# A change to a kernel

A Trainium2 kernel in raw Bass. Each change is traced through the code before it is run; then its result is given, and at the end why.

## The inputs

From the reference program:

~~~python
D_MODEL = 1024
BATCH = 1
SEQ = 2048
DEPTH = 1
DEC_BATCH = 8
DEC_SEQ = 4
PAST_LEN = 2048
PAGE_SIZE = 128
HEAD_DIM = 64
N_ATTN_HEADS = 8
ATTN_WIDTH = N_ATTN_HEADS * HEAD_DIM
CONV_WIDTH = D_MODEL - ATTN_WIDTH
CONV_KERNEL = 31
CONV_HIST = CONV_KERNEL - 1
IN_WIDTH = 3 * ATTN_WIDTH + 2 * CONV_WIDTH
DILATED_PATTERNS = ((128, 1), (512, 4), (2048, 16))
WINDOW_MAX = max(w for w, _ in DILATED_PATTERNS)
NUM_BUCKETS = 32
MAX_DISTANCE = WINDOW_MAX
D_FF = 4 * D_MODEL
N_MOD = 6
EPS = 1e-6
kernel_name = "hybrid_dilated_attn_conformer_conv_step"
_drawn_inputs = setup_inputs
def setup_inputs(seed: int = 0) -> dict:
    key = jax.random.key(seed)
    ks = jax.random.split(key, 24)
    f32 = jnp.float32
    winc = min(WINDOW_MAX, PAST_LEN)
    nrm = lambda k, shape, s: s * jax.random.normal(k, shape, f32)
    return {
        "x_prompt": nrm(ks[0], (BATCH, SEQ, D_MODEL), 1.0),
        "x_sample": nrm(ks[1], (DEC_BATCH, DEC_SEQ, D_MODEL), 1.0),
        "cache_k": nrm(ks[2], (DEPTH, DEC_BATCH, winc, N_ATTN_HEADS, HEAD_DIM), 1.0),
        "cache_v": nrm(ks[3], (DEPTH, DEC_BATCH, winc, N_ATTN_HEADS, HEAD_DIM), 1.0),
        "state_conv": nrm(ks[4], (DEPTH, DEC_BATCH, CONV_HIST, CONV_WIDTH), 0.5),
        "c_prompt": nrm(ks[5], (BATCH, D_MODEL), 1.0),
        "c_sample": nrm(ks[6], (DEC_BATCH, D_MODEL), 1.0),
        "rel_bias": nrm(ks[7], (NUM_BUCKETS, N_ATTN_HEADS), 0.5),
        "norm1_g": 1.0 + nrm(ks[8], (DEPTH, D_MODEL), 0.02),
        "norm2_g": 1.0 + nrm(ks[9], (DEPTH, D_MODEL), 0.02),
        "w_ada": nrm(ks[10], (DEPTH, D_MODEL, N_MOD * D_MODEL), 0.5 * D_MODEL ** -0.5),
        "b_ada": nrm(ks[11], (DEPTH, N_MOD * D_MODEL), 0.02),
        "w_in": nrm(ks[12], (DEPTH, D_MODEL, IN_WIDTH), D_MODEL ** -0.5),
        "q_norm_g": 1.0 + nrm(ks[13], (DEPTH, HEAD_DIM), 0.02),
        "k_norm_g": 1.0 + nrm(ks[14], (DEPTH, HEAD_DIM), 0.02),
        "conv_dw": nrm(ks[15], (DEPTH, CONV_KERNEL, CONV_WIDTH), CONV_KERNEL ** -0.5),
        "conv_dw_b": nrm(ks[16], (DEPTH, CONV_WIDTH), 0.02),
        "conv_ln_g": 1.0 + nrm(ks[17], (DEPTH, CONV_WIDTH), 0.02),
        "conv_ln_b": nrm(ks[18], (DEPTH, CONV_WIDTH), 0.02),
        "w_pw2": nrm(ks[19], (DEPTH, CONV_WIDTH, CONV_WIDTH), CONV_WIDTH ** -0.5),
        "w_o": nrm(ks[20], (DEPTH, D_MODEL, D_MODEL), D_MODEL ** -0.5),
        "w_ff1": nrm(ks[21], (DEPTH, D_MODEL, D_FF), D_MODEL ** -0.5),
        "w_ff2": nrm(ks[22], (DEPTH, D_FF, D_MODEL), D_FF ** -0.5),
    }
def setup_inputs(seed=0):
    import zlib
    import numpy as np
    out = dict(_drawn_inputs(seed))
    spreads = {}
    factors = {'rel_bias': 4.233,
     'norm1_g': 2.864,
     'norm2_g': 6.217,
     'q_norm_g': 30.769,
     'k_norm_g': 8.587,
     'conv_dw_b': 8.0,
     'conv_ln_g': 27.521,
     'conv_ln_b': 70.684}
    for name, (base, spread) in spreads.items():
        noise = np.random.default_rng([zlib.crc32(name.encode()), seed]).standard_normal(out[name].shape)
        drawn = base * np.exp(spread * noise) if base else spread * noise
        out[name] = jnp.asarray(drawn.astype(out[name].dtype))
    for name, factor in factors.items():
        out[name] = (out[name] * factor).astype(out[name].dtype)
    return out
~~~

## The kernel

This version passes the check below. Parts that the changes do not touch are left out, as marked.

~~~python
from contextlib import ExitStack
import numpy as np
import concourse.bass as bass
from concourse import mybir
F32 = mybir.dt.float32
F32R = mybir.dt.float32r
U32 = mybir.dt.uint32
I32 = mybir.dt.int32
ALU = mybir.AluOpType
ACT = mybir.ActivationFunctionType
AX = mybir.AxisListType
P = 128
D = 1024
KT = D // P
SEQ = 2048
NT = SEQ // P
DB, DS = 8, 4
NS = DB * DS
WINC = 2048
H, DH = 8, 64
AW = H * DH
CW = 512
CC = CW // P
TAPS = 31
HIST = TAPS - 1
# ... lines 26 to 28 left out
NB = 128
PATTERNS = ((128, 1), (512, 4), (2048, 16))
BUCKETS = 32
MAXD = 2048
# ... lines 33 to 37 left out
M_SH1, M_SC1, M_SH2, M_SC2, M_G2, M_ALL = 0, 8, 16, 24, 32, 40
SKEYS = 4 * P + DS
RW = 384
# ... lines 41 to 45 left out
    scale = np.float32(np.log(MAXD / exact))
# ... lines 47 to 49 left out
    hot_p = np.zeros((BUCKETS + 1, 3, RW), np.float32)
# ... lines 51 to 59 left out
    hot_s = np.zeros((DS, BUCKETS, 3, SKEYS), np.float32)
    out_s = np.zeros((DS, 3, SKEYS), np.float32)
# ... lines 62 to 72 left out
    sel_t = np.zeros((DS, P), np.float32)
    for t in range(DS):
        sel_t[t, t::DS] = 1.0
    own_t = np.repeat(np.eye(DS, dtype=np.float32), BUCKETS, axis=0)
# ... lines 77 to 79 left out
def build(nc, I, O):
# ... lines 81 to 98 left out
    with whole:
        stage_sems = []
        def sem(name):
            stage_sems.append(nc.alloc_semaphore(name=name))
            return stage_sems[-1]
# ... lines 104 to 107 left out
        def keep(name, shape, dt=F32):
            return whole.enter_context(nc.sbuf_tensor(name, shape, dt))
        ident = keep("ident", [P, P])
        modT = keep("modT", [P, M_ALL, 9])
        vecT = keep("vecT", [P, V_ALL])
        tapT = keep("tapT", [P, TAPS * CC])
        gain1 = keep("gain1", [P, KT, 9])
        gain2 = keep("gain2", [P, KT, 9])
        rstd1 = keep("rstd1", [P, NT + 1])
        STORES = ("copied", "v_out0", "v_out1", "k_out0", "k_out1", "tail_out", "y_out0", "y_out1", "y_out2", "y_out3")
        stored = {name: whole.enter_context(nc.semaphore(name)) for name in STORES}
# ... lines 119 to 163 left out
        gluT = held.enter_context(nc.sbuf_tensor("gluT", [P, CC, HIST + SEQ], F32))
        conv = ExitStack()
        with conv:
# ... lines 167 to 170 left out
            def cv(name, shape, dt=F32):
                return conv.enter_context(nc.sbuf_tensor(name, shape, dt))
# ... lines 173 to 175 left out
            last_hi = both.enter_context(nc.sbuf_tensor("last_hi", [P, 2, KT, P], F32R))
            last_lo = both.enter_context(nc.sbuf_tensor("last_lo", [P, 2, KT, P], F32R))
# ... lines 178 to 212 left out
            front = ExitStack()
            def fr(name, shape, dt=F32):
                return front.enter_context(nc.sbuf_tensor("vu_" + name, shape, dt))
            NCOL = AW + 2 * CW
            NC = NCOL // 512
            COL0 = 2 * AW
            QC = 256
            NQ = 4 * D // QC
            w_hi = fr("w_hi", [P, KT, NCOL], F32R)
            w_lo = fr("w_lo", [P, KT, NCOL], F32R)
            x_in = fr("x_in", [P, 2, D])
            cT = fr("cT", [P, KT, 32])
            sel9 = fr("sel9", [P, 9])
# ... lines 226 to 231 stand in the diff
                def sb(name, shape, dt=F32):
                    return st.enter_context(nc.sbuf_tensor(name, shape, dt))
                def ps(name, shape, dt=F32):
                    return st.enter_context(nc.psum_tensor(name, shape, dt))
                NW = 3
                WC = 4
                SC = 387
                NTB = 3 + 4
                c_all = sb("c_all", [P, D])
                c_sb = c_all[0:9, :]
                h_full = c_all[:].rearrange("p (k t) -> p k t", k=KT)
                glu_flat = gluT[:].rearrange("p c t -> p (c t)")
# ... lines 244 to 246 left out
                vecs = sb("vecs", [V_ALL, P])
                taps = sb("taps", [TAPS * CC, P])
# ... lines 249 to 272 stand in the diff
                id_zero, id_done = sem("id_zero"), sem("id_done")
# ... lines 274 to 287 stand in the diff
                    @block.gpsimd
                    def _(pool):
                        pool.memset(ident[:], 0.0).then_inc(id_zero, 1)
                        pool.wait_ge(id_zero, 1)
                        pool.affine_select(out=ident[:], in_=ident[:], compare_op=ALU.not_equal, fill=1.0, base=0,
                                           pattern=[[-1, P]], channel_multiplier=1).then_inc(id_done, 1)
                        pool.wait_ge(tb_done, 3)
                        pool.dma_start(brow_d, biasB[:]).then_inc(tb_out, 16)
                        for g in range(3, NTB):
                            cols = table_cols(g)
                            pool.wait_ge(tb_done, g + 1)
# ... lines 299 to 303 left out
                    def _(sp):
                        sp.dma_start(c_sb[8:9, :], I["c_prompt"]).then_inc(c_in, 16)
                        sp.dma_start(c_sb[0:8, :], I["c_sample"]).then_inc(c_in, 16)
                        w_view = I["w_ada"][0].rearrange("(k p) n -> p k n", p=P)
                        def load_ada(n):
                            if n >= NW:
                                sp.wait_ge(mod_pe, n - NW + 1)
                            sp.dma_start(w_ring[n % NW], w_view[:, :, n * 512:(n + 1) * 512]).then_inc(wa_in[n % NW], 16)
                        def load_w(k):
                            if k < WS:
                                sp.wait_ge(mod_pe, 2 + k // 2)
# ... lines 315 to 326 stand in the diff
                                 (vecs[V_N2:V_N2 + 8, :], I["norm2_g"][0].rearrange("(k p) -> k p", p=P)),
                                 (vecs[V_CB:V_CB + 4, :], I["conv_dw_b"][0].rearrange("(k p) -> k p", p=P)),
                                 (vecs[V_LG:V_LG + 4, :], I["conv_ln_g"][0].rearrange("(k p) -> k p", p=P)),
                                 (vecs[V_LB:V_LB + 4, :], I["conv_ln_b"][0].rearrange("(k p) -> k p", p=P)),
# ... lines 331 to 338 stand in the diff
                        assert len(small) == SMALL
                        act.wait_ge(c_in, 32)
                        act.activation(sig_c, c_sb, ACT.Sigmoid).then_inc(sig_done, 1)
                        for dst, src in small:
                            act.dma_start(dst, src).then_inc(small_in, 16)
                        def part_copy(n):
                            act.wait_ge(mod_pe, n + 1)
                            if n >= 2:
                                act.wait_ge(sel_pe, n - 1)
                            act.activation(part0[:, n % 2], mod_ps[n % 2], ACT.Copy).then_inc(part_d, 1)
# ... lines 349 to 378 stand in the diff
                        pe.wait_ge(silu_done, 1)
                        for k in range(KT):
                            mm = pe.transpose(cT_ps[:, k * 9:(k + 1) * 9], c_sb[:, k * P:(k + 1) * P], ident[0:9, 0:9])
                        mm.then_inc(cT_pe, 1)
                        def partial(n):
                            pe.wait_ge(wa_in[n % NW], 16 * (n // NW + 1))
# ... lines 385 to 391 left out
                        def select(n):
                            pe.wait_ge(part_d, n + 1)
                            if n >= 1:
                                pe.wait_ge(sel_d, n)
                            for j in range(4):
                                o = (4 * n + j) * 9
                                mm = pe.matmul(modT_ps[:, o:o + 9], part0[:, n % 2, j * P:(j + 1) * P], sel9[:], start=True, stop=True)
                            mm.then_inc(sel_pe, 1)
                        pe.wait_ge(cT_done, 1)
                        partial(0)
                        partial(1)
# ... lines 403 to 428 stand in the diff
                        step(v.memset(ssq[:], 1.0))
                        step(v.memset(cT[:], 0.0))
                        v.wait_ge(sig_done, 1)
                        v.tensor_tensor(c_sb, c_sb, sig_c, ALU.mult).then_inc(silu_done, 1)
                        v.wait_ge(id_done, 1)
                        step(v.tensor_tensor(sel9[:], ident[:, 0:9], ident[:, 32:41], ALU.add))
                        step(v.tensor_tensor(sel9[:], sel9[:], ident[:, 64:73], ALU.add))
                        step(v.tensor_tensor(sel9[:], sel9[:], ident[:, 96:105], ALU.add))
                        v.wait_ge(cT_pe, 1)
                        v.tensor_copy(cT[:, :, 0:9], cT_ps[:, 0:KT * 9].rearrange("p (k b) -> p k b", b=9)).then_inc(cT_done, 1)
                        v.wait_ge(small_in, 16 * SMALL)
                        step(v.memset(rel33[BUCKETS:BUCKETS + 1, :], 1.0))
                        for t in range(DS):
                            ins = v.tensor_scalar(pairE[:, :, :, t], relS[:].unsqueeze(1).to_broadcast([P, 4, H]), ownT[:, t:t + 1], None, ALU.mult)
                        step(ins)
                        v.sem_inc(rel_ready, 1)
# ... lines 445 to 450 stand in the diff
                                v.tensor_copy(biasB[:, g * RW:(g + 1) * RW], tb_ps[g % 2][0:H, 0:RW]).then_inc(tb_done, 1)
                            else:
# ... lines 453 to 459 stand in the diff
                                                 vecT[:, V_BA + 4 * n:V_BA + 4 * n + 4].unsqueeze(2).to_broadcast([P, 4, 9]), ALU.add))
                            v.sem_inc(sel_d, 1)
# ... lines 462 to 484 stand in the diff
                    return st.enter_context(nc.sbuf_tensor("vu_" + name, shape, dt))
                def ps(name, shape, dt=F32):
                    return st.enter_context(nc.psum_tensor("vu_" + name, shape, dt))
                def sm(name):
                    return sem("vu_" + name)
                x_nrm = sb("x_nrm", [P, D])
                h_full = sb("h_full", [P, KT, P])
                h_hi, h_lo = last_hi, last_lo
# ... lines 493 to 495 left out
                dwp = sb("dwp", [P, CC, PIECE])
                part = sb("part", [P, QC])
# ... lines 498 to 504 stand in the diff
                sel_pe, sel_d, row_out, rep_out = sm("sel_pe"), sm("sel_done"), sm("row_out"), sm("rep_out")
                sq_done, rs_done = sm("sq_done"), sm("rs_done")
                x_ld = [sm("x_ld0"), sm("x_ld1")]
                hs_out = [sm("hs_out0"), sm("hs_out1")]
                x_nrmd, xt_pe, h_done, hi_done, lo_done = sm("x_nrm_done"), sm("xt_pe"), sm("h_done"), sm("hi_done"), sm("lo_done")
                z_pe, hv = sm("z_pe"), sm("hv")
# ... lines 511 to 513 left out
                tail_out, hist_in, hist_pe, hist_cp = stored["tail_out"], sm("hist_in"), sm("hist_pe"), sm("hist_cp")
                early_ops = [(s, j) for s in range(2) for j in range(TAPS)]
                with nc.Block() as block:
                    @block.sync
                    def _(sp):
                        def load_x(i):
                            if i >= 2:
                                sp.wait_ge(x_nrmd, i - 1)
                            src = I["x_prompt"][0, i * P:(i + 1) * P, :] if i < NT else I["x_sample"].rearrange("b t d -> (b t) d")
                            sp.dma_start(x_in[0:rows_of(i), i % 2], src).then_inc(x_ld[i % 2], 16)
# ... lines 524 to 529 left out
                        def store_h(i):
                            if i >= NT - 1:
                                return
                            sp.wait_ge(lo_done, i + 1)
                            n = rows_of(i)
                            for part, tile in ((0, h_hi), (1, h_lo)):
                                sp.dma_start(hs_d[i, part, :, :, 0:n], tile[:, i % 2, :, 0:n].bitcast(F32)).then_inc(hs_out[i % 2], 16)
                        def store_piece(s):
# ... lines 538 to 545 stand in the diff
                        for i in range(NT + 1):
                            if i + 4 <= NT:
                                load_x(i + 4)
# ... lines 549 to 594 left out
                    def _(act):
                        def square(i):
                            n = rows_of(i)
                            act.wait_ge(x_ld[i % 2], 16 * (i // 2))
                            act.activation(x_nrm[0:n], x_in[0:n, i % 2], ACT.Square, accum_out=ssq[0:n, i:i + 1]).then_inc(sq_done, 1)
                        def squares(i):
                            act.wait_ge(xt_pe, i)
                            act.wait_ge(x_nrmd, i)
                            square(i)
                            if i + 1 <= NT:
                                act.wait_ge(sq_done, i - 1)
                                square(i + 1)
                        def norm_x(i):
                            n = rows_of(i)
                            if i >= 2:
                                act.wait_ge(rs_done, i // 2)
                                act.wait_ge(sq_done, min(2 * (i // 2), NT - 1))
                            if i >= 1:
                                act.wait_ge(xt_pe, i)
                            act.activation(x_nrm[0:n], x_in[0:n, i % 2], ACT.Copy, scale=rstd1[0:n, i:i + 1]).then_inc(x_nrmd, 1)
                        def modulate(i):
                            act.wait_ge(xt_pe, i + 1)
                            if i >= 1:
                                act.wait_ge(lo_done, i)
                            for k in range(KT):
                                ins = act.activation(h_full[:, k, :], xt_ps[:, k, :], ACT.Identity,
                                                     bias=modT[:, M_SH1 + k, 8:9], scale=gain1[:, k, 8:9])
                            ins.then_inc(h_done, 1)
                        def split_hi(i):
                            n = rows_of(i)
                            act.wait_ge(h_done, i + 1)
                            if i >= 2:
# ... lines 627 to 646 stand in the diff
                            act.activation(v_sb[0:n, i % 2], z_ps[(3 * i) % 4][0:n], ACT.Copy).then_inc(v_done, 1)
                            act.wait_ge(z_pe, 3 * i + 3)
# ... lines 649 to 654 stand in the diff
                                    act.wait_ge(sel_pe, i)
                                act.activation(part[:], q_ps[:, 0:QC], ACT.Copy).then_inc(part_d, 1)
                    @block.vector
                    def _(v):
                        step = Chain(v, hv)
                        def split_lo(i):
                            n = rows_of(i)
                            v.wait_ge(hi_done, i + 1)
                            v.tensor_tensor(h_lo[:, i % 2, :, 0:n], h_full[:, :, 0:n], h_hi[:, i % 2, :, 0:n].bitcast(F32),
                                            ALU.subtract).then_inc(lo_done, 1)
# ... lines 665 to 683 left out
                        def selected(q):
# ... lines 685 to 689 left out
                            else:
                                j = 8 + 2 * q
                                v.tensor_tensor(modT[:, j:j + 2, :], q_ps[:, QC:QC + 18].rearrange("p (j b) -> p j b", b=9),
                                                vecT[:, V_BA + j + 8:V_BA + j + 10].unsqueeze(2).to_broadcast([P, 2, 9]), ALU.add).then_inc(sel_d, 1)
                        def inverse(i):
                            m = min(2, NT + 1 - i)
                            v.wait_ge(sq_done, i + m - 2)
                            step(v.tensor_scalar(rstd1[:, i:i + m], ssq[:, i:i + m], 1.0 / D, EPS, ALU.mult, ALU.add))
# ... lines 698 to 712 stand in the diff
                            v.wait_ge(gate_done, i + 1)
                            v.wait_ge(v_done, i + 1)
                            if i >= 2:
                                v.wait_ge(g_pe, i - 1)
# ... lines 717 to 722 stand in the diff
                            if i in (4, 8):
                                v.wait_ge(g_out, i)
                            mine = early_ops[2 * TAPS * (i - 4) // 12:2 * TAPS * (i - 3) // 12] if 4 <= i < NT else []
                            early(mine[:2])
                            if i < NQ:
# ... lines 728 to 739 left out
                        v.wait_ge(sel_d, NQ)
# ... lines 741 to 744 left out
                    def _(pe):
                        def turn_x(i):
                            n = rows_of(i)
                            pe.wait_ge(x_nrmd, i + 1)
                            if i >= 1:
                                pe.wait_ge(h_done, i)
# ... lines 751 to 760 stand in the diff
                                z = z_ps[g % 4][0:n, :]
                                for k in range(KT):
                                    hi, lo = h_hi[:, i % 2, k, 0:n], h_lo[:, i % 2, k, 0:n]
                                    cols = slice(c * 512, (c + 1) * 512)
                                    pe.matmul(z, hi, w_hi[:, k, cols], start=k == 0, stop=False)
                                    pe.matmul(z, hi, w_lo[:, k, cols], start=False, stop=False)
                                    mm = pe.matmul(z, lo, w_hi[:, k, cols], start=False, stop=k == KT - 1)
                                mm.then_inc(z_pe, 1)
                        def turn_glu(i):
# ... lines 770 to 776 left out
                        def partial(q):
# ... lines 778 to 785 left out
                        def select(q):
# ... lines 787 to 790 left out
                                mm = pe.matmul(q_ps[0:9, QC:2 * QC], sel9[:], part[:], start=True, stop=True)
                            else:
# ... lines 793 to 820 stand in the diff
            first = ExitStack()
            def right(name, shape):
                return first.enter_context(nc.sbuf_tensor(name, shape, F32, side="right"))
# ... lines 824 to 847 left out
            with ExitStack() as st:
                def sb(name, shape, dt=F32):
                    return st.enter_context(nc.sbuf_tensor("qk_" + name, shape, dt))
                def ps(name, shape, dt=F32):
                    return st.enter_context(nc.psum_tensor("qk_" + name, shape, dt))
                def sm(name):
                    return sem("qk_" + name)
                HB = 3
                w_hi = sb("w_hi", [P, KT, 2 * AW], F32R)
                w_lo = sb("w_lo", [P, KT, 2 * AW], F32R)
# ... lines 858 to 872 left out
                z_ps = [ps(f"z_ps{i}", [P, 512]) for i in range(6)]
# ... lines 874 to 1070 left out
            with ExitStack() as st:
                def sb(name, shape, dt=F32):
                    return st.enter_context(nc.sbuf_tensor("pa_" + name, shape, dt))
                def ps(name, shape, dt=F32):
                    return st.enter_context(nc.psum_tensor("pa_" + name, shape, dt))
# ... lines 1076 to 1078 left out
                bias = sb("bias", [P, H - 2, 3, 2 * NB])
# ... lines 1080 to 1286 left out
        with ExitStack() as st:
            def sb(name, shape, dt=F32):
                return st.enter_context(nc.sbuf_tensor("sa_" + name, shape, dt))
            def ps(name, shape, dt=F32):
                return st.enter_context(nc.psum_tensor("sa_" + name, shape, dt))
# ... lines 1292 to 1513 left out
        with ExitStack() as st:
            def sb(name, shape, dt=F32):
                return st.enter_context(nc.sbuf_tensor("mx_" + name, shape, dt))
            def ps(name, shape, dt=F32):
                return st.enter_context(nc.psum_tensor("mx_" + name, shape, dt))
# ... lines 1519 to 1531 left out
            x_in = sb("x_in", [P, 2, D])
# ... lines 1533 to 1581 left out
                    def load_x(i):
                        n = rows_of(i)
                        t = slice(i * P, i * P + n)
                        if i >= 2:
                            sp.wait_ge(S["x1_d_"], i - 1)
                        src = I["x_prompt"][0, t, :] if i < NT else I["x_sample"].rearrange("b t d -> (b t) d")
                        sp.dma_start(x_in[0:n, i % 2], src).then_inc(x_in_s[i % 2], 16)
# ... lines 1589 to 1678 left out
                    def split_w(n):
                        act.wait_ge(w_ld[n % 2], 16 * (n // 2 + 1))
                        act.activation(wo_hi[:, n], w_raw[:, n % 2], ACT.Copy).then_inc(S["w_hid"], 1)
                    def square(i):
                        n = rows_of(i)
                        act.wait_ge(S["x1_d_"], i + 1)
                        if i >= 1:
                            act.wait_ge(S["rs2_d"], i)
                            act.wait_ge(S["x1q"], i)
                        act.activation(x1_sq[0:n], x1[0:n, i % 2], ACT.Square, accum_out=rs2[0:n, 1:2]).then_inc(S["x1q"], 1)
# ... lines 1689 to 1727 left out
                    def split_w(n):
                        v.wait_ge(S["w_hid"], n + 1)
                        v.tensor_tensor(wo_lo[:, n], w_raw[:, n % 2], wo_hi[:, n].bitcast(F32), ALU.subtract).then_inc(S["w_lod"], 1)
# ... lines 1731 to 1874 left out
                    def turn_x(i):
                        n = rows_of(i)
                        pe.wait_ge(S["x1n_d"], i + 1)
                        if i >= 1:
                            pe.wait_ge(S["h2_d_"], i)
                        for k in range(KT):
                            mm = pe.transpose(h_ps[:, k, 0:n], x1n[0:n, k * P:(k + 1) * P], ident[0:n, 0:n])
                        mm.then_inc(S["h_pe"], 1)
# ... lines 1883 to 1918 left out
            def sb(name, shape, dt=F32):
                return st.enter_context(nc.sbuf_tensor("ff_" + name, shape, dt))
            def ps(name, shape, dt=F32):
                return st.enter_context(nc.psum_tensor("ff_" + name, shape, dt))
# ... lines 1923 to 1939 left out
            w_hi = sb("w_hi", [P, WR, 512], F32R)
            w_lo = sb("w_lo", [P, WR, 512], F32R)
# ... lines 1942 to 2611 left out
    arrays, ins, outs = {}, {}, {}
# ... lines 2613 to 2616 left out
        ins[name] = nc.dram_tensor(f"in_{name}_dram", a.shape, mybir.dt.from_np(a.dtype), kind="ExternalInput").ap()
# ... lines 2618 to 2622 left out
~~~

## The check

Each version is built for the chip and then run in the instruction-level simulator with its race detector on. The run must end, and the outputs must be finite and agree with the reference within bounds. A version can fail by a data race, a semaphore race, a deadlock, NaN or inf, wrong values, a read of memory that it has not written, or a refusal by the build. The simulator fills memory that was never written with NaN and refuses most reads of bytes that still belong to an earlier tile.

## Change 1, to the kernel above

~~~diff
--- before.py
+++ after.py
@@ -226,6 +226,12 @@
             ssq = fr("ssq", [P, NT + 1])
             rs_a = fr("rs_a", [P, 2])
             rs_t = fr("rs_t", [P, 2])
+            z_ps = [front.enter_context(nc.psum_tensor(f"vu_z_ps{i}", [P, 512], F32)) for i in range(4)]
+            def first_product(pe, k, c, hi, lo):
+                z, cols = z_ps[c][:], slice(c * 512, (c + 1) * 512)
+                pe.matmul(z, hi, w_hi[:, k, cols], start=k == 0, stop=False)
+                pe.matmul(z, hi, w_lo[:, k, cols], start=False, stop=False)
+                return pe.matmul(z, lo, w_hi[:, k, cols], start=False, stop=k == KT - 1)
             def q_slot(d):
                 return w_ring4[:, d % 4].rearrange("p (k c) -> p k c", k=4)
             with ExitStack() as st:
@@ -249,24 +255,22 @@
                 rel33 = sb("rel33", [BUCKETS + 1, H])
                 relS = sb("relS", [P, H])
                 ownT = sb("ownT", [P, DS])
-                selT = sb("selT", [DS, P])
                 pairE = sb("pairE", [P, 4, H, DS])
                 hotP = sb("hotP", [BUCKETS + 1, 3 * RW])
                 hotS = sb("hotS", [P, 3 * SKEYS])
-                outS = sb("outS", [DS, 3 * SKEYS])
+                outS = sb("outS", [P, 3 * SKEYS])
                 biasB = sb("biasB", [H, 3 * RW])
                 biasS = sb("biasS", [P, 2, SC])
                 part0 = gluS[:].rearrange("p c b t -> p (c b t)")[:, 0:D].rearrange("p (a c) -> p a c", a=2)
-                x_sq = part0.rearrange("p a c -> p (a c)")
-                x_nrm = x_sq
+                x_sq = c_all[:]
+                x_nrm = [c_all[:], part0.rearrange("p a c -> p (a c)")]
                 w_raw = [glu_flat[:, KT * 512:KT * 512 + NCOL], glu_flat[:, KT * 512 + NCOL:KT * 512 + 2 * NCOL],
                          dwq_flat[:, 0:NCOL], dwq_flat[:, NCOL:2 * NCOL],
                          glu_flat[:, 0:NCOL], glu_flat[:, NCOL:2 * NCOL]]
                 WS = len(w_raw)
-                sig_c = x_sq[0:9]
-                cT_ps = ps("cT_ps", [P, 512])
-                vec_ps = ps("vec_ps", [P, 512])
-                tb_ps = [ps(f"tb_ps{i}", [P, 512]) for i in range(2)]
+                sig_c = x_nrm[1][0:9]
+                cT_ps, vec_ps = z_ps[0], z_ps[1]
+                tb_ps = [z_ps[3], ps("tb_ps", [P, 512])]
                 mod_both = ps("mod_both", [P, KT, P])
                 mod_ps = [mod_both[:, 4 * i:4 * i + 4].rearrange("p k t -> p (k t)") for i in range(2)]
                 modT_ps = ps("modT_ps", [P, 512])
@@ -274,14 +278,16 @@
                 c_in, sig_done, silu_done, cT_pe, cT_done = sem("c_in"), sem("sig_done"), sem("silu_done"), sem("cT_pe"), sem("cT_done")
                 wa_in = [sem(f"wada_in{i}") for i in range(NW)]
                 w_ld = [sem(f"w_ld{i}") for i in range(WS)]
-                x_nrmd, xt_pe, h_done, hi_done = sem("x_nrm_done"), sem("xt_pe"), sem("h_done"), sem("hi_done")
+                x_nrmd, xt_pe, h_done, hi_done, lo_done = sem("x_nrm_done"), sem("xt_pe"), sem("h_done"), sem("hi_done"), sem("lo_done")
+                z_done, x_next = sem("z_done"), sem("x_next")
                 small_in, mod_pe, part_d, sel_pe, sel_d = sem("small_in"), sem("mod_pe"), sem("part_done"), sem("sel_pe"), sem("sel_done")
-                vec_pe, vec_done, x_ld, sq_done = sem("vec_pe"), sem("vec_done"), sem("x_ld"), sem("sq_done")
+                vec_pe, vec_done, sq_done = sem("vec_pe"), sem("vec_done"), sem("sq_done")
+                x_ld = [sem("x_ld0"), sem("x_ld1")]
                 w_hid, w_lod = sem("w_hi_done"), sem("w_lo_done")
-                rs_done = sem("rs_done")
+                rs_done, gain_done = sem("rs_done"), sem("gain_done")
                 rel_ready, tb_pe, tb_done, tb_out, v0 = sem("rel_ready"), sem("tb_pe"), sem("tb_done"), sem("tb_out"), sem("v0")
                 ps_out = [sem("ps_out0"), sem("ps_out1")]
-                SMALL = 17
+                SMALL = 16
                 def table_cols(g):
                     return slice((g - 3) * SC, min((g - 2) * SC, 3 * SKEYS))
                 with nc.Block() as block:
@@ -315,12 +321,19 @@
                             else:
                                 sp.wait_ge(w_lod, k - WS + 1)
                             sp.dma_start(w_raw[k % WS], I["w_in"][0, k * P:(k + 1) * P, COL0:COL0 + NCOL]).then_inc(w_ld[k % WS], 16)
-                        for n in range(WC):
+                        def load_x(i):
+                            sp.dma_start(x_in[:, i], I["x_prompt"][0, i * P:(i + 1) * P, :]).then_inc(x_ld[i], 16)
+                        for n in range(NW):
                             load_ada(n)
-                        for i in range(2):
-                            sp.dma_start(x_in[:, i], I["x_prompt"][0, i * P:(i + 1) * P, :]).then_inc(x_ld, 16)
+                        load_x(0)
+                        load_ada(NW)
+                        load_x(1)
                         for k in range(KT):
                             load_w(k)
+                        for i in range(2):
+                            sp.wait_ge(x_nrmd, i + 1)
+                            sp.dma_start(x_in[:, i], I["x_prompt"][0, (i + 2) * P:(i + 3) * P, :]).then_inc(x_next, 16)
+                        sp.wait_ge(x_next, 32)
                     @block.scalar
                     def _(act):
                         small = [(vecs[V_N1:V_N1 + 8, :], I["norm1_g"][0].rearrange("(k p) -> k p", p=P)),
@@ -331,8 +344,9 @@
                                  (vecs[V_BA:V_BA + 48, :], I["b_ada"][0].rearrange("(k p) -> k p", p=P)),
                                  (taps[:], I["conv_dw"][0].rearrange("j (k p) -> (j k) p", p=P)),
                                  (rel33[0:BUCKETS, :], I["rel_bias"]),
-                                 (hotP[:], I["hot_p"]), (hotS[:], I["hot_s"]), (outS[:], I["out_s"]),
-                                 (ownT[:], I["own_t"]), (selT[:], I["sel_t"])]
+                                 (hotP[:], I["hot_p"]), (hotS[:], I["hot_s"]),
+                                 (outS[:], bass.AP(I["out_s"].tensor, 0, [[0, P // DS], [3 * SKEYS, DS], [1, 3 * SKEYS]])),
+                                 (ownT[:], I["own_t"])]
                         for t in range(2):
                             small.append((relS[64 * t:64 * t + 32, :], I["rel_bias"]))
                             small.append((relS[64 * t + 32:64 * t + 64, :], I["rel_bias"]))
@@ -349,30 +363,52 @@
                         def split_w(k):
                             act.wait_ge(w_ld[k % WS], 16 * (k // WS + 1))
                             act.activation(w_hi[:, k], w_raw[k % WS], ACT.Copy).then_inc(w_hid, 1)
-                        for n in range(WC):
-                            part_copy(n)
-                        act.wait_ge(x_ld, 32)
-                        act.wait_ge(sel_pe, WC)
-                        act.wait_ge(v0, 1)
-                        for i in range(2):
-                            if i == 1:
+                        def square(i):
+                            act.wait_ge(x_ld[i], 16)
+                            if i == 0:
+                                act.wait_ge(cT_pe, 1)
+                                act.wait_ge(v0, 1)
+                            else:
                                 act.wait_ge(sq_done, 1)
                             act.activation(x_sq, x_in[:, i], ACT.Square, accum_out=ssq[:, i:i + 1]).then_inc(sq_done, 1)
-                        for k in range(KT):
+                        def norm_x(i):
+                            act.wait_ge(rs_done, 1)
+                            if i == 0:
+                                act.wait_ge(sq_done, 2)
+                            else:
+                                act.wait_ge(sel_pe, WC)
+                            act.activation(x_nrm[i], x_in[:, i], ACT.Copy, scale=rstd1[:, i:i + 1]).then_inc(x_nrmd, 1)
+                        def modulate(i):
+                            act.wait_ge(xt_pe, i + 1)
+                            if i == 0:
+                                act.wait_ge(gain_done, 1)
+                            else:
+                                act.wait_ge(lo_done, 1)
+                            for j in range(KT):
+                                ins = act.activation(h_full[:, j, :], mod_both[:, j, :], ACT.Identity,
+                                                     bias=modT[:, M_SH1 + j, 8:9], scale=gain1[:, j, 8:9])
+                            ins.then_inc(h_done, 1)
+                        def split_h(i):
+                            act.wait_ge(h_done, i + 1)
+                            act.activation(last_hi[:, i], h_full[:], ACT.Copy).then_inc(hi_done, 1)
+                        for n in range(3):
+                            part_copy(n)
+                        square(0)
+                        part_copy(3)
+                        square(1)
+                        norm_x(0)
+                        split_w(0)
+                        modulate(0)
+                        split_h(0)
+                        split_w(1)
+                        split_w(2)
+                        norm_x(1)
+                        split_w(3)
+                        split_w(4)
+                        modulate(1)
+                        split_h(1)
+                        for k in range(5, KT):
                             split_w(k)
-                            if k == 1:
-                                act.wait_ge(rs_done, 1)
-                                act.wait_ge(sq_done, 2)
-                                act.activation(x_nrm, x_in[:, 0], ACT.Copy, scale=rstd1[:, 0:1]).then_inc(x_nrmd, 1)
-                            if k == 2:
-                                act.wait_ge(xt_pe, 1)
-                                for j in range(KT):
-                                    ins = act.activation(h_full[:, j, :], mod_both[:, j, :], ACT.Identity,
-                                                         bias=modT[:, M_SH1 + j, 8:9], scale=gain1[:, j, 8:9])
-                                ins.then_inc(h_done, 1)
-                            if k == 3:
-                                act.wait_ge(h_done, 1)
-                                act.activation(last_hi[:, 0], h_full[:], ACT.Copy).then_inc(hi_done, 1)
                     @block.tensor
                     def _(pe):
                         pe.wait_ge(id_done, 1)
@@ -403,26 +439,47 @@
                         pe.wait_ge(small_in, 16 * SMALL)
                         pe.transpose(vec_ps[:, 0:V_ALL], vecs[:], ident[0:V_ALL, 0:V_ALL])
                         pe.transpose(vec_ps[:, 128:128 + TAPS * CC], taps[:], ident[0:TAPS * CC, 0:TAPS * CC]).then_inc(vec_pe, 1)
-                        for n in range(WC):
-                            if n >= 2:
-                                partial(n)
-                            select(n)
-                        pe.wait_ge(rel_ready, 1)
-                        for g in range(NTB):
+                        def table(g):
+                            if g == 0:
+                                pe.wait_ge(rel_ready, 1)
                             if g >= 2:
                                 pe.wait_ge(tb_done, g - 1)
                             if g < 3:
                                 pe.matmul(tb_ps[g % 2][0:H, 0:RW], rel33[:], hotP[:, g * RW:(g + 1) * RW], start=True, stop=True).then_inc(tb_pe, 1)
-                                if g == 1:
-                                    pe.wait_ge(x_nrmd, 1)
-                                    for k in range(KT):
-                                        mm = pe.transpose(mod_both[:, k, :], x_nrm[:, k * P:(k + 1) * P], ident[:])
-                                    mm.then_inc(xt_pe, 1)
                             else:
                                 cols = table_cols(g)
-                                out = tb_ps[g % 2][:, 0:cols.stop - cols.start]
-                                pe.matmul(out, pairE[:].rearrange("p b h t -> p (b h t)"), hotS[:, cols], start=True, stop=False)
-                                pe.matmul(out, selT[:], outS[:, cols], start=False, stop=True).then_inc(tb_pe, 1)
+                                pe.matmul(tb_ps[g % 2][:, 0:cols.stop - cols.start], pairE[:].rearrange("p b h t -> p (b h t)"), hotS[:, cols],
+                                          start=True, stop=True).then_inc(tb_pe, 1)
+                        def turn_x(i):
+                            pe.wait_ge(x_nrmd, i + 1)
+                            if i == 1:
+                                pe.wait_ge(h_done, 1)
+                            for k in range(KT):
+                                mm = pe.transpose(mod_both[:, k, :], x_nrm[i][:, k * P:(k + 1) * P], ident[:])
+                            mm.then_inc(xt_pe, 1)
+                        select(0)
+                        table(0)
+                        table(1)
+                        select(1)
+                        partial(2)
+                        select(2)
+                        table(2)
+                        table(3)
+                        partial(3)
+                        select(3)
+                        table(4)
+                        turn_x(0)
+                        table(5)
+                        table(6)
+                        pe.wait_ge(lo_done, 1)
+                        pe.wait_ge(vec_done, 1)
+                        for k in range(KT):
+                            pe.wait_ge(w_lod, k + 1)
+                            for c in range(NC):
+                                mm = first_product(pe, k, c, last_hi[:, 0, k], last_lo[:, 0, k])
+                            if k == 5:
+                                turn_x(1)
+                        mm.then_inc(z_done, 1)
                     @block.vector
                     def _(v):
                         step = Chain(v, v0)
@@ -445,6 +502,7 @@
                         v.wait_ge(vec_pe, 1)
                         v.tensor_copy(vecT[:], vec_ps[:, 0:V_ALL])
                         step(v.tensor_copy(tapT[:], vec_ps[:, 128:128 + TAPS * CC]))
+                        v.sem_inc(vec_done, 1)
                         def table(g):
                             v.wait_ge(tb_pe, g + 1)
                             if g < 3:
@@ -453,7 +511,8 @@
                                 cols = table_cols(g)
                                 if g >= 5:
                                     v.wait_ge(ps_out[g % 2], 16 * ((g - 3) // 2))
-                                v.tensor_copy(biasS[:, g % 2, 0:cols.stop - cols.start], tb_ps[g % 2][:, 0:cols.stop - cols.start]).then_inc(tb_done, 1)
+                                v.tensor_tensor(biasS[:, g % 2, 0:cols.stop - cols.start], tb_ps[g % 2][:, 0:cols.stop - cols.start], outS[:, cols],
+                                                ALU.add).then_inc(tb_done, 1)
                         def shifted(n):
                             v.wait_ge(sel_pe, n + 1)
                             step(v.tensor_tensor(modT[:, 4 * n:4 * n + 4, :], modT_ps[:, 36 * n:36 * n + 36].rearrange("p (j b) -> p j b", b=9),
@@ -462,23 +521,37 @@
                         def split_w(k):
                             v.wait_ge(w_hid, k + 1)
                             v.tensor_tensor(w_lo[:, k], w_raw[k % WS], w_hi[:, k].bitcast(F32), ALU.subtract).then_inc(w_lod, 1)
-                        for n in range(WC):
-                            shifted(n)
+                        def split_lo(i):
+                            v.wait_ge(hi_done, i + 1)
+                            v.tensor_tensor(last_lo[:, i], h_full[:], last_hi[:, i].bitcast(F32), ALU.subtract).then_inc(lo_done, 1)
+                        shifted(0)
+                        table(0)
+                        table(1)
+                        shifted(1)
+                        shifted(2)
+                        table(2)
+                        table(3)
+                        shifted(3)
                         step(v.scalar_tensor_tensor(out=gain1[:], in0=modT[:, M_SC1:M_SC1 + 8, :], scalar=1.0,
                                                     in1=vecT[:, V_N1:V_N1 + 8].unsqueeze(2).to_broadcast([P, KT, 9]),
                                                     op0=ALU.add, op1=ALU.mult))
-                        table(0)
+                        v.sem_inc(gain_done, 1)
                         v.wait_ge(sq_done, 2)
                         step(v.tensor_scalar(rs_a[:], ssq[:, 0:2], 1.0 / D, EPS, ALU.mult, ALU.add))
                         rsqrt(v, step, rstd1[:, 0:2], rs_a[:], rs_t[:])
                         v.sem_inc(rs_done, 1)
-                        for k in range(KT):
+                        table(4)
+                        split_w(0)
+                        table(5)
+                        split_lo(0)
+                        split_w(1)
+                        split_w(2)
+                        table(6)
+                        for k in range(3, 6):
                             split_w(k)
-                            if 1 <= k < NTB:
-                                table(k)
-                            if k == 4:
-                                v.wait_ge(hi_done, 1)
-                                v.tensor_tensor(last_lo[:, 0], h_full[:], last_hi[:, 0].bitcast(F32), ALU.subtract)
+                        split_lo(1)
+                        for k in range(6, KT):
+                            split_w(k)
             end_stage()
             with ExitStack() as st:
                 def sb(name, shape, dt=F32):
@@ -498,7 +571,6 @@
                 g_rows = sb("g_rows", [9, QC])
                 hist = dwp[:].rearrange("p c t -> p (c t)").rearrange("p (a c) -> p a c", c=CW)
                 xt_ps = ps("xt_ps", [P, KT, P])
-                z_ps = [ps(f"z_ps{i}", [P, 512]) for i in range(4)]
                 g_ps = ps("g_ps", [P, CC, P])
                 q_ps = ps("q_ps", [P, 2 * QC])
                 q_ld, q_pe, part_d = [sm(f"q_ld{i}") for i in range(4)], sm("q_pe"), sm("part_done")
@@ -538,8 +610,6 @@
                             sp.wait_ge(dw_done, s + 1)
                             sp.dma_start(dw_d[:, :, s * PIECE:(s + 1) * PIECE], dwp[:]).then_inc(dw_out, 16)
                         sp.dma_start(hist[0:120, 0:2], I["state_conv"][0].rearrange("(a b) t c -> (b t) a c", a=2)).then_inc(hist_in, 16)
-                        load_x(2)
-                        load_x(3)
                         for d in range(4):
                             load_q(d)
                         sp.dma_start(O["new_conv_sample"][0, :, 0:HIST - DS, :], I["state_conv"][0, :, DS:HIST, :]).then_inc(tail_out, 16)
@@ -627,20 +697,8 @@
                                 act.wait_ge(z_pe, NC * (i - 1))
                                 act.wait_ge(hs_out[i % 2], 32 * (i // 2))
                             act.activation(h_hi[:, i % 2, :, 0:n], h_full[:, :, 0:n], ACT.Copy).then_inc(hi_done, 1)
-                        act.sem_inc(x_nrmd, 1)
-                        act.sem_inc(h_done, 1)
-                        act.sem_inc(hi_done, 1)
-                        norm_x(1)
-                        for i in range(NT + 1):
+                        def outputs(i):
                             n = rows_of(i)
-                            if i % 2 == 0 and i + 2 <= NT:
-                                squares(i + 2)
-                            if i + 1 < NT:
-                                modulate(i + 1)
-                            if i + 1 <= NT:
-                                split_hi(i + 1)
-                            if i + 2 <= NT:
-                                norm_x(i + 2)
                             if i >= 2:
                                 act.wait_ge(v_out[i % 2], 16 * (i // 2))
                             act.wait_ge(z_pe, 3 * i + 1)
@@ -649,6 +707,23 @@
                             if i >= 2:
                                 act.wait_ge(glu_done, i - 1)
                             act.activation(gate[0:n, i % 2], z_ps[(3 * i + 2) % 4][0:n], ACT.Sigmoid).then_inc(gate_done, 1)
+                        act.sem_inc(x_nrmd, 2)
+                        act.sem_inc(h_done, 2)
+                        act.sem_inc(hi_done, 2)
+                        for i in range(2):
+                            act.sem_inc(x_ld[i], 16)
+                        outputs(0)
+                        for i in range(NT + 1):
+                            if i % 2 == 0 and i + 2 <= NT:
+                                squares(i + 2)
+                            if 1 <= i and i + 1 < NT:
+                                modulate(i + 1)
+                            if 1 <= i and i + 1 <= NT:
+                                split_hi(i + 1)
+                            if i + 2 <= NT:
+                                norm_x(i + 2)
+                            if i >= 1:
+                                outputs(i)
                             if i < NQ:
                                 act.wait_ge(q_pe, 2 * i + 2)
                                 if i >= 1:
@@ -698,15 +773,14 @@
                             step(v.tensor_copy(rs_a[:, 0:m], rstd1[:, i:i + m]))
                             rsqrt(v, step, rstd1[:, i:i + m], rs_a[:, 0:m], rs_t[:, 0:m])
                             v.sem_inc(rs_done, 1)
-                        v.sem_inc(lo_done, 1)
-                        v.memset(gluT[:, :, 0:HIST], 0.0)
-                        split_lo(1)
-                        for a in range(2):
+                        def history(a):
                             v.wait_ge(hist_pe, a + 1)
                             for c in range(CC):
                                 ins = v.tensor_copy(gluS[:, c, 4 * a:4 * a + 4, 0:HIST],
                                                     g_ps[:, c, 0:120].rearrange("p (b t) -> p b t", t=HIST))
                             ins.then_inc(hist_cp, 1)
+                        v.sem_inc(lo_done, 2)
+                        v.memset(gluT[:, :, 0:HIST], 0.0)
                         inverse(2)
                         for i in range(NT + 1):
                             n = rows_of(i)
@@ -717,6 +791,9 @@
                             if i == NT:
                                 v.wait_ge(g_pe, NT)
                             v.tensor_tensor(glu[0:n, i % 2], z_ps[(3 * i + 1) % 4][0:n], gate[0:n, i % 2], ALU.mult).then_inc(glu_done, 1)
+                            if i == 0:
+                                history(0)
+                                history(1)
                             if i >= 1:
                                 v.wait_ge(g_pe, i)
                                 v.tensor_copy(gluT[:, :, HIST + (i - 1) * P:HIST + i * P], g_ps[:]).then_inc(g_out, 1)
@@ -751,10 +828,10 @@
                             for k in range(KT):
                                 mm = pe.transpose(xt_ps[:, k, 0:n], x_nrm[0:n, k * P:(k + 1) * P], ident[0:n, 0:n])
                             mm.then_inc(xt_pe, 1)
-                        def products(i):
+                        def products(i, columns):
                             n = rows_of(i)
                             pe.wait_ge(lo_done, i + 1)
-                            for c in range(NC):
+                            for c in columns:
                                 g = NC * i + c
                                 if g >= 4:
                                     pe.wait_ge(glu_done, (g - 4) // 3 + 1)
@@ -793,28 +870,36 @@
                                 for j in range(2):
                                     mm = pe.matmul(q_ps[:, QC + 9 * j:QC + 9 * j + 9], part[:, j * P:(j + 1) * P], sel9[:], start=True, stop=True)
                             mm.then_inc(sel_pe, 1)
-                        def turn_hist():
-                            pe.wait_ge(hist_in, 16)
-                            for a in range(2):
-                                if a == 1:
-                                    pe.wait_ge(hist_cp, 1)
-                                for c in range(CC):
-                                    mm = pe.transpose(g_ps[:, c, 0:120], hist[0:120, a, c * P:(c + 1) * P], ident[0:120, 0:120])
-                                mm.then_inc(hist_pe, 1)
-                            pe.wait_ge(hist_cp, 2)
-                        pe.sem_inc(xt_pe, 1)
-                        for i in range(NT + 1):
+                        def turn_hist(a):
+                            if a == 0:
+                                pe.wait_ge(hist_in, 16)
+                            else:
+                                pe.wait_ge(hist_cp, 1)
+                            for c in range(CC):
+                                mm = pe.transpose(g_ps[:, c, 0:120], hist[0:120, a, c * P:(c + 1) * P], ident[0:120, 0:120])
+                            mm.then_inc(hist_pe, 1)
+                        pe.sem_inc(xt_pe, 2)
+                        pe.sem_inc(z_pe, NC)
+                        products(1, (0,))
+                        turn_hist(0)
+                        partial(0)
+                        products(1, (1,))
+                        turn_hist(1)
+                        select(0)
+                        turn_x(2)
+                        products(1, (2,))
+                        partial(1)
+                        pe.wait_ge(hist_cp, 2)
+                        turn_glu(0)
+                        for i in range(2, NT + 1):
                             if i < NT:
                                 turn_x(i + 1)
-                            if 1 <= i <= NQ:
+                            if i <= NQ:
                                 select(i - 1)
-                            products(i)
+                            products(i, range(NC))
                             if i < NQ:
                                 partial(i)
-                            if i == 0:
-                                turn_hist()
-                            if i >= 1:
-                                turn_glu(i - 1)
+                            turn_glu(i - 1)
                         turn_glu(NT)
             front.close()
             end_stage()
~~~

### Trace

1. Hunks in order.
- z_ps: four banks `vu_z_ps0..3` move into `front`, and `first_product` writes z_ps[0..2] (NC=3).
- Buffers: selT is removed, outS becomes [P, 3*SKEYS], x_sq and x_nrm[0] become c_all, x_nrm[1] becomes part0. cT_ps and vec_ps become z_ps[0], z_ps[1]; tb_ps becomes z_ps[3] plus one new bank.
- Semaphores: new lo_done, z_done, x_next, gain_done, and a split x_ld; SMALL becomes 16.
- sync: order of w_ada and x loads changes; two reloads of x_in are added.
- scalar: square, norm_x, modulate, split_h become functions interleaved with part_copy and split_w.
- tensor: tables interleave with selects; turn_x(0), the tile 0 products and turn_x(1) are added.
- vector: tables add outS; split_lo(0) and split_lo(1) are interleaved with split_w.
- Next stage: increments are handed over, the loops peel off tile 0 and part of tile 1, and history is split into halves.

2. PSUM count for the first block: z_ps 4 banks, tb_ps 1, mod_both [P,8,128] fp32 = 4096 bytes = 2, modT_ps 1. That is 8. For the next stage: z_ps 4, xt_ps 2, g_ps 1 (4*128*4 = 2048 bytes), q_ps 1, again 8. The trn2 PSUM has 8 banks per partition, so both sets fit.

3. Do the small loads still match `assert len(small) == SMALL`? N1, N2, CB, LG, LB, BA, taps, rel33, hotP, hotS, outS, ownT make 12, and the two trips over relS add 4: 16. The assert holds. outS is read through `[[0, P // DS], [3 * SKEYS, DS], [1, 3 * SKEYS]]`: 32 repeats of 4 rows, so partition p gets row p % 4. pairE flattens as (b h t) with t innermost, also p % 4. A repeated source is legal for a DMA, and every destination element is named once.

4. Is c_all safe with three roles (c_sb, x_sq/x_nrm[0], h_full)? square(0) waits `cT_pe, 1`, after the transposes that read c_sb. square(1) waits sq_done 1, norm_x(0) waits sq_done 2, modulate(0) waits xt_pe 1 (the transposes have read x_nrm[0]). modulate(1) waits `lo_done, 1`, after split_lo(0), itself behind hi_done 1. All accesses are ordered.

5. part0 as x_nrm[1]: norm_x(1) waits `sel_pe, WC` = 4, so the last select has read part0. sig_c lies there too; part_copy(0) overwrites it after mod_pe 1, which follows cT_done and thus silu_done. Ordered.

6. First trips of the select/table interleave. PE select(0) needs part_d 1; table(0) needs rel_ready, which the vector queue signals before shifted(0). select(1) needs sel_d 1 from shifted(0). table(2) needs tb_done 1, table(3) needs tb_done 2, and vector does table(0), table(1) before shifted(1). partial(3) then gives mod_pe 4, part_copy(3) runs after square(0), and select(3) follows. PE table(4) needs tb_done 3, from vector table(2), before shifted(3). No cycle so far.

7. turn_x(0) waits x_nrmd 1: norm_x(0) needs rs_done 1 and sq_done 2. Scalar reaches square(1) after part_copy(3); vector computes rstd1 after shifted(3) and gain1. mod_both is free because select(3) waited part_d 4. PE table(5) and table(6) need tb_done 4 and 5, from vector table(3) and table(4), both earlier than split_w(0). Then PE waits lo_done 1: scalar split_w(0), modulate(0), split_h(0), and vector split_w(0), table(5), split_lo(0). Each has its producer ahead. The first products may start; cT_ps and vec_ps have been read (cT_done, vec_done).

8. Now the product loop:
`pe.wait_ge(w_lod, k + 1)` ... `if k == 5:` `turn_x(1)`.
The suspicion: does w_lod reach 6 before xt_pe reaches 2?
Scalar order after split_h(0): split_w(1), split_w(2), norm_x(1), split_w(3), split_w(4), modulate(1), split_h(1), then `for k in range(5, KT): split_w(k)`. Each split_w adds 1 to w_hid, so w_hid is 5 when scalar meets modulate(1).
modulate(1) runs `act.wait_ge(xt_pe, i + 1)`, i.e. xt_pe >= 2. xt_pe is raised only by turn_x, once per call, so it is 1 after turn_x(0).

9. Vector: `for k in range(3, 6): split_w(k)`. split_w(5) runs `v.wait_ge(w_hid, k + 1)`, w_hid >= 6. w_hid stands at 5, so vector stops with w_lod = 5.
Tensor: k = 0..4 wait w_lod 1..5 and run. At k = 5 it waits w_lod >= 6 before its products, and turn_x(1) comes only after those products.

10. The circle: PE at k = 5 waits w_lod 6, from vector split_w(5). That waits w_hid 6, from scalar split_w(5). That stands behind modulate(1), which waits xt_pe 2. That comes from turn_x(1), behind PE's k = 5 wait. Could another instruction supply a count? The `act.sem_inc` and `pe.sem_inc(xt_pe, 2)` lines belong to the next block's own `vu_` semaphores, and in this block w_hid and w_lod are raised only in the two split_w functions. Each engine takes its own stream in order, and nothing there lets a later instruction pass a blocked wait. Loop bounds rechecked: w_lod k + 1 at k = 5 is 6, not 5. The circle stands on every schedule.

11. Remaining places. sync's load_w(6), load_w(7) need w_lod 1 and 2, met; the x_in reloads wait x_nrmd 1 and 2, after the reads by square and norm_x, so they complete. z_done has no printed waiter. In the next stage, x_ld is raised by 16 per slot, and square(2) waits `16 * (i // 2)` = 16: that matches a reload guarded by x_next 32. That stage is never reached.

12. Weighing: buffers, banks and counts examined before the product loop are ordered, so no race is met first on the printed lines. The certain fault is the four-semaphore circle among scalar, vector and tensor at k = 5. The run should stall there, as a deadlock.

Verdict before the run: it deadlocks (chance of passing: 2 in 100).

### Result

The version deadlocked.

~~~text
DeadlockException: Deadlock detected!
simulate(): machine quiescent with 27 timeline(s) still parked — deadlock:
  core 0 I-168: parked on SemWait { wait: SyncWait { sync_type: semaphore, id: 154, ant_name: Some("xt_pe"), wait_mode: sem_ge_imm, wait_value: Some(2), wait_reg: None }, receive_overhead_ns: 4 }
  core 0 I-337: parked on SemWait { wait: SyncWait { sync_type: semaphore, id: 171, ant_name: Some("w_lo_done"), wait_mode: sem_ge_imm, wait_value: Some(6), wait_reg: None }, receive_overhead_ns: 29 }
  core 0 I-481: parked on SemWait { wait: SyncWait { sync_type: semaphore, id: 170, ant_name: Some("w_hi_done"), wait_mode: sem_ge_imm, wait_value: Some(6), wait_reg: None }, receive_overhead_ns: 7 }
[cut]
~~~

## Trying a fix

Steps 8 to 10 found this circle. `xt_pe` wanting 2 is `modulate(1)`, `w_lo_done` wanting 6 is PE at k = 5, and `w_hi_done` wanting 6 is vector `split_w(5)`. The message is cut after these three. The repair must run `turn_x(1)` before PE waits for the sixth low half.

~~~diff
--- before.py
+++ after.py
@@ -478,5 +478,5 @@
                             for c in range(NC):
                                 mm = first_product(pe, k, c, last_hi[:, 0, k], last_lo[:, 0, k])
-                            if k == 5:
+                            if k == 4:
                                 turn_x(1)
                         mm.then_inc(z_done, 1)
~~~

After k = 4, PE has needed only `w_lod` 5, and scalar has issued `split_w(4)` before `modulate(1)`. `turn_x(1)` finds `x_nrmd` 2 from `norm_x(1)` and `h_done` 1, so `xt_pe` reaches 2 and `split_w(5)` follows. No buffer, bank or count changes. The remaining risk is a second fault in the handover to the next stage, where some waits are left out; its printed counts agree. Chance of passing: 87 in 100.

The patched version passed the check.

The pass confirms the circle and its cure in the simulator; the patched version was not run on a chip. `turn_x(1)` only moves one k earlier, so the change keeps all its work, with no wait added or loosened. The try's "must run `turn_x(1)` before PE waits for the sixth low half" is too strong: by the code, scalar `split_w(5)` put ahead of `modulate(1)` would also do, which no run tested.

## Why change 1 failed

A wait can be met only if the instruction that raises its count does not itself stand, through in-order streams and other waits, behind that wait. The earlier passing kernel had no product loop in this block and did not transpose or modulate the second tile there; its `modulate` work waited only `xt_pe` 1, raised between table matmuls.

The circle is made of semaphore waits in the program, so a chip would hang too (not run); the Trainium skill's page on debugging hangs names unsatisfiable semaphore waits as a cause.

The trace in hindsight. The forecast was right, by the real cause. Steps 8 to 10 decided it, and they hold.

One detail is false: step 12 speaks of a "four-semaphore circle", but step 10 needs only three semaphores, `w_lod`, `w_hid` and `xt_pe`.

The result bears out step 10's answer that no other instruction supplies the missing counts. Steps 3, 4, 5, 7 and 11, on buffers and handed-over counts, agree with the pass of the patched version, which keeps those lines and also ran the next stage.

To carry over. When split, modulate and transpose work is interleaved by hand over three in-order engines, count for each wait how many increments its producer has issued before its own next blocking wait; where they are too few, ask whether that blocking wait needs anything that stands behind the first one. Here that means comparing the k at which `turn_x(1)` is placed with the number of `split_w` calls ahead of `modulate(1)`.
